# A change to a kernel

A Trainium2 kernel in raw Bass. Each change is traced through the code before it is run; then its result is given, and at the end why.

## The inputs

From the reference program:

~~~python
D_MODEL = 1024
BATCH = 1
SEQ = 512
DEPTH = 1
N_META = 16
GRID_W = 64
Q_BLOCK = 128
ROPE_THETA = 10000.0
MLA_HEADS = 4
Q_LORA = 256
KV_LORA = 128
NOPE_DIM = 128
ROPE_DIM = 64
V_DIM = 128
QK_DIM = NOPE_DIM + ROPE_DIM
GQA_HEADS = 4
GQA_KV_HEADS = 2
GQA_DIM = 128
AXIAL_HALF = GQA_DIM // 2
MLA_WIDTH = MLA_HEADS * V_DIM
GQA_WIDTH = GQA_HEADS * GQA_DIM
MIX_WIDTH = MLA_WIDTH + GQA_WIDTH
IN_SPLITS = (Q_LORA, KV_LORA, ROPE_DIM, GQA_HEADS * GQA_DIM, GQA_KV_HEADS * GQA_DIM, GQA_KV_HEADS * GQA_DIM)
IN_COLS = sum(IN_SPLITS)
IN_OFFSETS = tuple(int(o) for o in np.cumsum(IN_SPLITS)[:-1])
N_EXPERTS = 32
TOP_K = 4
D_FF = D_MODEL
SWIGLU_LIMIT = 7.0
SWIGLU_ALPHA = 1.702
RMS_EPS = 1e-6
LN_EPS = 1e-5
DEEPNORM_ALPHA = (2.0 * DEPTH) ** 0.25
DEEPNORM_BETA = (8.0 * DEPTH) ** -0.25
CHUNK = 64
N_PREV_CHUNKS = 8
BAND = (N_PREV_CHUNKS + 1) * CHUNK
HEAD_DIM = 64
H_A = 8
H_B = 4
V_DIM_B = 2 * HEAD_DIM
W_A = H_A * HEAD_DIM
QK_B = H_B * 2 * HEAD_DIM
REL_CLIP = 128
def setup_inputs(seed=0):
    out = dict(first_inputs(seed))
    for name, value in second_inputs(seed + 1).items():
        if name != "x":
            out[name + "_2"] = value
    return out
def setup_inputs(seed=0):
    import zlib
    import numpy as np
    out = dict(_drawn_inputs(seed))
    spreads = {}
    factors = {'b_router': 3.862,
     'b_gate_up': 8.0,
     'b_down': 5.836,
     'b_gate_2': 6.491,
     'rel_bias_2': 3.876,
     'lambda_q1_2': 8.0,
     'lambda_k1_2': 8.0,
     'lambda_q2_2': 64.0,
     'lambda_k2_2': 51.616,
     'subln_g_2': 5.459,
     'ln1_b_2': 2.712,
     'ln2_b_2': 2.797}
    for name, (base, spread) in spreads.items():
        noise = np.random.default_rng([zlib.crc32(name.encode()), seed]).standard_normal(out[name].shape)
        drawn = base * np.exp(spread * noise) if base else spread * noise
        out[name] = __import__('jax').numpy.asarray(drawn.astype(out[name].dtype))
    for name, factor in factors.items():
        out[name] = (out[name] * factor).astype(out[name].dtype)
    return out
~~~

## The kernel

This version passes the check below. Parts that the changes do not touch are left out, as marked.

~~~python
import math
from contextlib import ExitStack
import concourse.bass as bass
from concourse import mybir
F32 = mybir.dt.float32
I32 = mybir.dt.int32
U32 = mybir.dt.uint32
F32R = mybir.dt.float32r
ALU = mybir.AluOpType
ACT = mybir.ActivationFunctionType
AX = mybir.AxisListType
P = 128
D = 1024
KD = D // P
S = 512
NT = S // P
META = 16
L = S + META
LH = L // 2
QLORA, KVLORA, ROPE, NOPE, VDIM = 256, 128, 64, 128, 128
HM = 4
HG, HKV = 4, 2
ZQA, ZKVA, ZKPE, ZQG, ZKG, ZVG = 0, 256, 384, 448, 960, 1216
ZCOLS = 1472
QK = NOPE + ROPE
# ... lines 26 to 36 left out
BW = 2048
CH = 12
CS = 6
# ... lines 40 to 47 left out
DH = 64
# ... lines 49 to 54 left out
CHAINS = {
# ... lines 56 to 59 left out
                     ("prefix_psum", 1), ("gT_psum", 1), ("base_psum", 8), ("extra_psum", 1), ("over_psum", 4), ("va2_psum", 4), ("qa2_psum", 4),
                     ("ka2_psum", 4), ("qb2_psum", 4), ("kb2_psum", 4), ("vb2_psum", 4),
                     ("mix2_psum", 8), ("ff2_psum", 16)],
    "scores_psum": [("s_psum", 32), ("sa_psum", 32), ("sb_psum", 32)],
    "probs_psum": [("pT_psum", 32), ("pTa_psum", 32), ("pTb_psum", 16)],
    "heads_psum": [("o_ready", 32), ("oa_psum", 32), ("ob_psum", 16)],
    "sums_psum": [("ss_psum", 11), ("logits_psum", 4), ("y_psum", 2), ("sum_psum", 8), ("gate0_psum", 8)],
    "turned_act": [("hT_act", 4), ("oT_hi", 8), ("h1T_act", 4), ("y_hi", 2), ("x2T_hi", 8), ("o2T_hi", 8), ("m_hi", 8), ("x3T_hi", 8),
                   ("ff_hi", 32)],
    "turned_dve": [("hT_dve", 5), ("h1T_dve", 4), ("x2T_lo", 8), ("m_lo", 8), ("x3T_lo", 8), ("ff_lo", 32)],
    "copied_act": [("z_raw", 14), ("vg_raw", 5), ("qr_raw", 4), ("qn_out", 4), ("v_out", 5), ("va2_out", 4),
# ... lines 71 to 77 stand in the diff
    "ln_gb": [(f"ln{n}_gb", 32) for n in range(5)],
    "misc_act": [("sines", 2), ("gate_exp", 4), ("lam_exp", 1), ("rows_out", 2), ("count_out", 1), ("prefix_out", 2), ("gT_out", 1)],
    "partner_dve": [("rope_sin", 14), ("rope2_sin", 8)],
# ... lines 81 to 87 stand in the diff
                  ("gates_listed", 1), ("over_named", 4), ("over_added", 4), ("over_listed", 3)],
    "routing_pool": [("sel_made", 1), ("bias_one", 1), ("sel_b_made", 1), ("extras", 1),
# ... lines 90 to 101 stand in the diff
    _at = 0
    for _signal, _count in _signals:
        BASE[_signal] = (_sem, _at)
        _at += _count
def plan_block2():
    ff = [(kind, 4 * half + c) for half in range(2) for kind in ("ff1", "ff2") for c in range(4)]
    return ([("in", c) for c in (2, 0, 1, 3, 4, 5, 6, 7)] + [("a", 0), ("in", 8), ("in", 9), ("b", 0), ("out", 0), ("out", 1)] + ff)
def build(nc, A, out):
    ctx = ExitStack()
    with ctx:
        def sb(name, shape, dt=F32):
# ... lines 113 to 122 left out
        PS = ctx.enter_context(nc.psum_tensor("PS", [P, 8, 512], F32))
# ... lines 124 to 127 left out
        ring_parts = nc.alloc_sbuf_tensor_at("ring_parts", [P, 2 * CS * BW], F32R, offset=ring_at)
# ... lines 129 to 157 left out
        def part(at, *shape, parts=P):
            return v(at, *shape, parts=parts, of=act_parts)
        HN = v(0, 5, D)
        HT = v(5120, KD, L)
        qnT = v(5120, HM, S)
        knT = v(7168, HM, L)
        qaT = v(9344, 2, S)
        kvaT = v(10368, L)
        kpe, kpe_all = v(10896, L, parts=ROPE), v(10896, L)
        qgT = v(11424, HG, S)
        kgT = v(13472, HKV, L)
# ... lines 169 to 174 stand in the diff
        cosM, sinM = v(22752, L, parts=ROPE), v(23280, L, parts=ROPE)
        cosG, sinG = v(23808, L), v(24336, L)
        rb = v(24864, 2, L)
        t1b = v(25920, L)
        kpe_sin = [v(4624, LH, parts=ROPE), v(11776, LH, parts=ROPE, of=ring)]
        lnG, lnB = v(22752, D), v(23776, D)
        gqa_rows, partner_rows = v(11424, HG * S + HKV * L), ring[:, 8192:8192 + HG * S + HKV * L]
        qg_partner = partner_rows[:, 0:HG * S].rearrange("p (h s) -> p h s", h=HG)
        kg_partner = partner_rows[:, HG * S:].rearrange("p (h s) -> p h s", h=HKV)
        w_in_s = ring[:, 0:KD * ZCOLS].rearrange("p (k c) -> p k c", k=KD)
        w_in_lo = ring_parts[:, 0:KD * ZCOLS].rearrange("p (k c) -> p k c", k=KD)
# ... lines 186 to 188 left out
        def w_in_hi(a, b):
            first, last, at = next(x for x in W_IN_PLACES if x[0] <= a < x[1])
            w = last - first
            return ring_parts[:, at:at + KD * w].rearrange("p (k c) -> p k c", k=KD)[:, :, a - first:b - first]
        x_hi = [part(at, L) for at in (14528, 15056, 15584, 16112, 18368, 18896, 19424, 4096)]
        x_lo = part(5120, KD, L)
        oThi = ring_parts[:, 8192:8192 + KD * S].rearrange("p (k s) -> p k s", k=KD)
        oTlo = [part(9216, 4, S), part(22528, 4, S)]
# ... lines 197 to 199 left out
        w_o_lo = ring_parts[:, 12288:20480].rearrange("p (k c) -> p k c", k=KD)
        w_o_hi = [part(at, D) for at in (5120, 6144, 7168, 8192, 14528, 15552, 18368, 19392)]
# ... lines 202 to 239 left out
        GT = part(5120, NT, P, parts=3 * E)
        Gf3 = part(5744, NT, 3 * E)
        bd3 = part(3072, D, parts=3 * E)
# ... lines 243 to 247 left out
        aThi, aTlo = part(4096, 2, 4 * T), part(5120, 2, 4 * T)
        bias2 = part(6144, D)
        bgu, bias_signed = v(0, D), v(1024, D)
        sel_b, selall_b = part(7168, P), v(7296, ITEMS + 1)
        xThi, xTlo = part(8192, KD, T), part(9216, KD, T)
        xg = v(10240, D)
        selall = v(11264, ITEMS + 1)
        sel = part(11312, P)
        slot_gate = v(11440, ITEMS + 1)
        ln2G, ln2B = v(8192, D), v(9216, D)
        places_last = part(10240, NT, P)
        place_of = small[:, 47:48]
        yhi, ylo = part(20480, D), part(21504, D)
        W1 = [ring[:, c * BW:(c + 1) * BW] for c in range(CH)]
        W1lo = [nc.alloc_sbuf_tensor_at(f"low{c}", [P, BW], F32R, offset=ring_at + 4 * BW * c)[:, :] for c in range(CH)]
        W1hi = [part(12288 + c * BW, BW) for c in range(CS)]
# ... lines 264 to 279 left out
        W2lo = [ring_parts[:, i * SW:(i + 1) * SW] for i in range(NW)]
        W2hi = [ring_parts[:, (NW + i) * SW:(NW + i + 1) * SW] for i in range(NH)]
        X2hi = part(4096, KD, S)
        X2lo = ring_parts[:, (NW + NH) * SW:].rearrange("p (k s) -> p k s", k=KD)
        o2hi = [part(14336, 4, S), part(16384, 4, S)]
        o2lo = [part(12288, 4, S), part(20480, 4, S)]
        G2 = v(8192, KD, S)
        M2 = v(22528, KD, S)
        mhi, mlo = part(8192, KD, S), part(22528, KD, S)
        hid = v(16384, FF // P // 2, S)
        hhi, hlo = part(8192, FF // P // 2, S), part(16384, FF // P // 2, S)
# ... lines 291 to 320 left out
        def past(name, value):
            on, base = BASE.get(name, (name, 0))
            return sem[on], base + value
        def signal(name, by=1):
            given[name] = given.get(name, 0) + by
            return sem[BASE.get(name, (name, 0))[0]]
# ... lines 327 to 335 left out
        def _(eng):
# ... lines 337 to 341 left out
            def mm(o, lhsT, rhs, first=True, last=True, **kw):
                return eng.matmul(o, lhsT, rhs, start=first, stop=last, **kw)
# ... lines 344 to 373 left out
            zb = [(ZQA, P, 0, S), (ZQA + P, P, 0, S), (ZKVA, P, 0, LH), (ZKVA, P, LH, L),
                  (ZKPE, ROPE, 0, LH), (ZKPE, ROPE, LH, L)]
            zb += [(ZQG + h * P, P, 0, S) for h in range(HG)]
            zb += [(ZKG + j * P, P, a, a + LH) for j in range(HKV) for a in (0, LH)]
# ... lines 378 to 413 left out
            def sum_squares(j):
                eng.wait_ge(*past("squared", j + 2))
                w = S if j == 0 or 3 <= j < 7 else LH
# ... lines 417 to 422 left out
            def partner(n):
                if n < 2:
                    eng.wait_ge(*past("z_raw", 6))
                    eng.wait_ge(*past("mats_in", 16))
                    m, src, w = permG[0:ROPE, 0:ROPE], kpe[:, n * LH:(n + 1) * LH], LH
                else:
                    eng.wait_ge(*past("qr_raw", n - 1))
                    m, src, w = permG[0:ROPE, 0:ROPE], qrT[:, n - 2, :], S
# ... lines 431 to 447 left out
            for t in range(5):
# ... lines 449 to 454 left out
                wh, rows = w_in_hi(ZVG, ZCOLS), slice(t * P, t * P + n)
                for k in range(KD):
                    mm(PS[0:n, b, 0:HKV * VDIM], x_hi[k][:, rows], wh[:, k, :], k == 0, False)
                    mm(PS[0:n, b, 0:HKV * VDIM], x_hi[k][:, rows], w_in_lo[:, k, ZVG:ZCOLS], False, False)
                    ins = mm(PS[0:n, b, 0:HKV * VDIM], x_lo[:, k, rows], wh[:, k, :], False, k == KD - 1)
# ... lines 460 to 464 left out
            for h in range(HM):
# ... lines 466 to 468 left out
                for k in range(2):
                    ins = mm(PS[0:ROPE, b, :], wqb[:, k, h * QK + NOPE:(h + 1) * QK], qaT[:, k, :], k == 0, k == 1)
                ins.then_inc(put("qr_psum", b), 1)
            for h in range(HM):
# ... lines 473 to 481 left out
            for h in range(HM):
                for a in range(2):
                    b = next_bank()
                    eng.wait_ge(*free[b])
                    free[b] = past("kn_out", 2 * h + a + 1)
                    ins = mm(PS[:, b, 0:LH], wkvb[:, h * 256:h * 256 + NOPE], kvaT[:, a * LH:(a + 1) * LH])
                    ins.then_inc(put("kn_psum", b), 1)
            wv = wkvb.rearrange("p (h c) -> p h c", h=HM)[:, :, NOPE:]
            for t in range(5):
                n = P if t < NT else META
                b = next_bank()
                eng.wait_ge(*free[b])
                free[b] = past("v_out", t + 1)
                mm(PS[0:n, b, :].rearrange("p (h c) -> p h c", h=HM), kvaT[:, t * P:t * P + n], wv).then_inc(
                    put("v_psum", b), 1)
# ... lines 497 to 507 stand in the diff
                    b = next_bank()
                    eng.wait_ge(*free[b])
                    free[b] = past("prob", u + 1)
# ... lines 511 to 517 stand in the diff
            def turn_probs(u):
                eng.wait_ge(*past("prob", u + 1))
                b0 = next_bank()
                eng.wait_ge(*free[b0])
                free[b0] = past("pT_out", 2 * u + 1)
                b1 = next_bank()
                eng.wait_ge(*free[b1])
                free[b1] = past("pT_out", 2 * u + 2)
                for j in range(4):
                    eng.transpose(PS[:, b0, j * P:(j + 1) * P], Pb[:, u % 2, j * P:(j + 1) * P], ident)
                eng.transpose(PS[0:META, b1, 0:P], Pb[:, u % 2, 4 * P:L], ident).then_inc(put("pT_psum", b1), 1)
# ... lines 529 to 535 stand in the diff
                eng.wait_ge(*free[b])
                free[b] = past("o_out", u + 1)
                for j in range(5):
                    g = (h - HM) // 2
                    val = V[:, j, h * P:(h + 1) * P] if h < HM else Vg[:, j, g * P:(g + 1) * P]
                    ins = mm(PS[:, b, 0:P], PTb[:, u % 2, j * P:(j + 1) * P], val, j == 0, j == 4)
                ins.then_inc(put("o_ready", b), 1)
            def turn_heads1(g, t):
                eng.wait_ge(*past("o_out", 16 * (g + 1)))
                turn([O[:, t, (4 * g + j) * P:(4 * g + j + 1) * P] for j in range(4)], "oT_psum",
                     ("oT_out", NT * g + t + 1))
            U = (HM + HG) * NT
            for u in range(U + 2):
                if u == HM * NT:
                    eng.wait_ge(*past("rope_done", 14))
# ... lines 551 to 574 left out
            def project(g, t):
                eng.wait_ge(*past("oT_out", NT * g + t + 1))
                rows = slice(t * P, (t + 1) * P)
                for hf in range(2):
# ... lines 579 to 582 left out
                    for k in range(4 * g, 4 * g + 4):
                        if t == 0 and hf == 0:
                            eng.wait_ge(*past("wo_low", k + 1))
                        mm(PS[:, b, :], oThi[:, k, rows], w_o_hi[k][:, cols], k == 4 * g, False)
                        mm(PS[:, b, :], oThi[:, k, rows], w_o_lo[:, k, cols], False, False)
                        ins = mm(PS[:, b, :], oTlo[g][:, k - 4 * g, rows], w_o_hi[k][:, cols], False, k == 4 * g + 3)
# ... lines 589 to 683 left out
            def bf3(banks, lhs, c, kk, first, last, place=None, halves=range(2)):
                hi = W1hi[c % CS if place is None else place]
# ... lines 686 to 701 left out
            def bias(block, late=False, more=False):
                which = (sel, sel_b)[block]
                for q in range(4):
                    rows, first = slice(32 * q, 32 * q + 32), not (late and q < 2 or more)
                    ins = mm(PS[:, q, :], which[rows, :], bias2[rows, block * 512:(block + 1) * 512], first,
# ... lines 707 to 876 left out
            def product(b, w, cols, x, rows, nk, tokens_first=False, piece=None):
                for k in piece or range(nk):
                    wk, xk = [p[:, k, cols] for p in w], [p[:, k, rows] for p in x]
# ... lines 880 to 909 left out
            for c, name in enumerate(("qa2", "ka2"), 1):
                w = slot(c)
                for f in range(4):
                    b = next_bank()
                    eng.wait_ge(*free[b])
                    free[b] = past(f"{name}_out", f + 1)
                    product(b, w, block_of(f), X2, ALL, KD).then_inc(put(f"{name}_psum", b), 1)
            def beside(n):
# ... lines 918 to 920 left out
                if n % 2 == 0:
                    eng.wait_ge(*free[b])
                    free[b] = past(f"{name}_out" if g < 12 else "gate0_raw", f + 1 if g < 16 else f + 5)
# ... lines 924 to 929 left out
            def scores_a(q):
# ... lines 931 to 935 left out
                for e in range(2):
                    rows = slice(DH * e, DH * (e + 1))
                    mm(PS[:, e, 0:n], qa2[rows, pair, t * P:(t + 1) * P], ka2[rows, pair, 0:n]).then_inc(
# ... lines 939 to 960 left out
            for name in ("qa2", "ka2", "va2"):
                eng.wait_ge(*past(f"{name}_out", 4))
# ... lines 963 to 1001 left out
            def turn_heads(g):
                for t in range(NT):
# ... lines 1004 to 1006 left out
                    free[b] = past("o2T_lo", NT * g + t + 1)
# ... lines 1008 to 1025 left out
            for br_ in range(2):
# ... lines 1027 to 1033 left out
                eng.wait_ge(*past("o2T_lo", NT * (br_ + 1)))
                w = slot(8 + 3 * br_)
                for f in range(KD):
                    b = next_bank()
                    eng.wait_ge(*free[b])
                    free[b] = past(f"branch{br_}_out", f + 1)
# ... lines 1040 to 1070 left out
            def hidden_block(n, b, w, rows):
                for k in range(KD):
                    ins = mm3(PS[:, b, rows], [p[:, k, block_of(n % 4)] for p in w], [p[:, k, rows] for p in X2],
# ... lines 1074 to 1120 left out
        def _(eng):
# ... lines 1122 to 1132 left out
            for t in range(NT):
                eng.dma_start(HN[:, t, :], A["x"][0, t * P:(t + 1) * P, :]).then_inc(signal(f"x{t}_in", 16), 16)
# ... lines 1135 to 1141 left out
            eng.dma_start(lnB, A["ln_emb_b"].rearrange("(o d) -> o d", o=1).to_broadcast([P, D])).then_inc(
                signal("ln0_gb", 16), 16)
            eng.dma_start(gq[:, :], A["gain_columns"]).then_inc(signal("gains_in", 16), 16)
            eng.dma_start(wqb, A["w_q_b"][0].rearrange("(k p) c -> p k c", p=P)).then_inc(signal("wq_in", 16), 16)
            eng.dma_start(wkvb, A["w_kv_b"][0]).then_inc(signal("wq_in", 16), 16)
            eng.wait_ge(*past("h0_scaled", NT))
            eng.dma_start(v(22752, 2, L, parts=ROPE), A["c_rope_m"]).then_inc(signal("rope_in", 16), 16)
            eng.dma_start(v(23808, 2, L), A["c_rope_g"]).then_inc(signal("rope_in", 16), 16)
            eng.wait_ge(*past("z_psum", 14))
            eng.wait_ge(*past("vg_psum", 5))
            eng.wait_ge(*past("normed", 11))
# ... lines 1153 to 1162 stand in the diff
            eng.dma_start(ln1B, A["ln1_b"].to_broadcast([P, D])).then_inc(signal("ln1_gb", 16), 16)
            for m, name in enumerate(("q1", "k1", "q2", "k2")):
                eng.dma_start(lamv[:, m, :], A[f"lambda_{name}_2"].to_broadcast([P, DH])).then_inc(
                    signal("lam_in", 16), 16)
            eng.dma_start(subg, A["subln_g_2"].rearrange("o p -> p o")).then_inc(signal("lam_in", 16), 16)
            eng.dma_start(bgc[:, :], A["gate_bias_columns"]).then_inc(signal("bgc_in", 16), 16)
            eng.dma_start(wr, A["w_router"][0].rearrange("(k p) c -> p k c", p=P)).then_inc(
                signal("router_in", 16), 16)
            eng.dma_start(br, A["b_router"].to_broadcast([P, E])).then_inc(signal("router_in", 16), 16)
            for m in range(3):
                eng.dma_start(bd[m * E:(m + 1) * E, :], A["b_down"][0]).then_inc(signal("router_in", 16), 16)
# ... lines 1174 to 1225 left out
            def load_sums(t):
                eng.dma_start(XN[:, t, :], acc_d[t * P:(t + 1) * P, :]).then_inc(signal(f"sum{t}_in", 16), 16)
            for n, (kind, c) in enumerate(plan_block2()):
                if n < 2:
                    eng.wait_ge(sem["gate_up_used"], final * 8 + (2 * n + 2))
                if n == 2:
                    down_loads(final + 1, LAST)
                    eng.wait_ge(sem["added"], (n_extra + E) * 16)
# ... lines 1234 to 1242 left out
                if n == NW:
                    for t in range(NT):
                        eng.wait_ge(*past("ln2_out", t + 1))
                        eng.dma_start(x2_d[t * P:(t + 1) * P, :], XN[:, t, :]).then_inc(signal(f"x2_{t}_out", 16), 16)
# ... lines 1247 to 1252 left out
                eng.dma_start(slot2(n), src[kind](c)).then_inc(signal(f"slot{n % NW}_in", 16), 16)
                if n == 11:
                    for t in range(NT):
                        eng.wait_ge(*past("o2T_psum", NT + t + 1))
                        eng.wait_ge(*past(f"x2_{t}_out", 16))
# ... lines 1258 to 1263 left out
        def _(eng):
# ... lines 1265 to 1277 left out
            def centre(n):
                t = EMBED_ORDER[n]
                rows = P if t < NT else META
                eng.wait_ge(*past("ln0_scale", n + 1))
                A_(HN[0:rows, t, :], HN[0:rows, t, :], ACT.Identity, scale=rst[0:rows, t:t + 1],
                   bias=small[0:rows, 24 + t:25 + t]).then_inc(signal("ln0_out"), 1)
            for n, t in enumerate(EMBED_ORDER):
                rows = P if t < NT else META
                eng.wait_ge(*past("ln0_var", n + 1))
                A_(std[0:rows, t:t + 1], mv[0:rows, t, 1:2], ACT.Sqrt, bias=EPS_LN[0:rows, :]).then_inc(
# ... lines 1288 to 1295 left out
            def raw(n):
# ... lines 1297 to 1300 left out
                elif n < 4:
                    A_(kvaT[:, (n - 2) * LH:(n - 1) * LH], b[:, 0:LH], ACT.Copy).then_inc(signal("z_raw"), 1)
                elif n < 6:
                    A_(kpe[:, (n - 4) * LH:(n - 3) * LH], b[0:ROPE, 0:LH], ACT.Copy).then_inc(signal("z_raw"), 1)
                elif n < 10:
                    A_(qgT[:, n - 6, :], b, ACT.Copy).then_inc(signal("z_raw"), 1)
                else:
                    j = n - 10
                    A_(kgT[:, j // 2, j % 2 * LH:(j % 2 + 1) * LH], b[:, 0:LH], ACT.Copy).then_inc(signal("z_raw"), 1)
            def rms_std(j):
                w, dim = (S, QLORA) if j == 0 else (LH, KVLORA) if j < 3 else (S, P) if j < 7 else (LH, P)
# ... lines 1312 to 1316 left out
            def square(j, n):
                w, m = (S, n) if j == 0 else (LH if j < 3 or j >= 7 else S, 0)
# ... lines 1319 to 1331 left out
            def meta_high():
                eng.wait_ge(*past("hT_dve", 5))
                for k in range(KD):
                    ins = A_(x_hi[k][:, S:L], HT[:, k, S:L], ACT.Copy)
                ins.then_inc(signal("x_high"), 1)
            for g in range(3):
                w_in_high(g)
            for k in range(KD - 1):
                x_high(k)
            raw(0)
            square(0, 0)
            x_high(KD - 1)
            meta_high()
            for g in range(3, 5):
                w_in_high(g)
            raw(1)
# ... lines 1348 to 1354 stand in the diff
                if n < 4:
                    square(n - 1, n)
            for n in range(6, 14):
                raw(n)
                square(n - 3, n)
                rms_std(n - 5)
            for t in range(5):
                n = P if t < NT else META
                eng.wait_ge(*past("vg_psum", t + 1))
                A_(Vg[0:n, t, :], bank_of("vg_psum", t + 1)[0:n, 0:HKV * VDIM], ACT.Copy).then_inc(
                    signal("vg_raw"), 1)
                if t < 2:
                    rms_std(9 + t)
            eng.wait_ge(*past("rope_done", 2))
            for h in range(HM):
                eng.wait_ge(*past("qr_psum", h + 1))
                A_(qrT[:, h, :], bank_of("qr_psum", h + 1)[0:ROPE, :], ACT.Copy).then_inc(signal("qr_raw"), 1)
# ... lines 1372 to 1380 stand in the diff
                eng.wait_ge(*past("max", u + 1))
                if u >= 2:
                    eng.wait_ge(*past("pT_psum", u - 1))
                b = where["s_psum", u + 1]
                sc = (QK if u // NT < HM else P) ** -0.5
                A_(Pb[:, u % 2, :].rearrange("p (a k) -> p a k", a=2), PS[:, b - 1:b + 1, 0:LH], ACT.Exp,
                          bias=small[:, u % 2:u % 2 + 1], scale=sc, accum_out=small[:, 4 + u % 4:5 + u % 4]).then_inc(
                              signal("prob"), 1)
            def out_heads(u):
                h, t = u // NT, u % NT
                eng.wait_ge(*past("inv", u + 1))
# ... lines 1392 to 1400 left out
            def heads_std(g):
                A_(std[:, 4 * g:4 * g + 4], small[:, 16 + 4 * g:20 + 4 * g], ACT.Sqrt, scale=1.0 / 512,
                   bias=EPS_1).then_inc(signal("o_std"), 1)
# ... lines 1404 to 1410 left out
            U = (HM + HG) * NT
# ... lines 1412 to 1446 left out
            def turned_tile(t):
# ... lines 1448 to 1451 left out
                eng.dma_start(h1_d[t * P:(t + 1) * P, :], H1[:, t, :]).then_inc(signal(f"h1_{t}_out", 16), 16)
# ... lines 1453 to 1500 left out
            def take_product(i):
                eng.wait_ge(sem["down_used"], 4 * i)
                eng.wait_ge(sem["added"], 16 * i - 16)
# ... lines 1504 to 1580 left out
            def split_weights(n):
                eng.wait_ge(*past(f"slot{n % NW}_in", 16 * (n // NW + 1)))
# ... lines 1583 to 1585 left out
            def split_piece(n, m):
                cols = slice(m * SW // PIECES, (m + 1) * SW // PIECES)
                if m == 0:
                    eng.wait_ge(*past(f"slot{n % NW}_in", 16 * (n // NW + 1)))
# ... lines 1590 to 1598 left out
            def keep(name, f):
                eng.wait_ge(*past(f"{name}_psum", f + 1))
                A_(kept[name][:, f, :], bank_of(f"{name}_psum", f + 1), ACT.Copy,
                   scale=DH ** -0.5 if name == "qa2" else 1.0).then_inc(signal(f"{name}_out"), 1)
# ... lines 1603 to 1633 left out
            def out_a(q):
# ... lines 1635 to 1637 left out
                if q == 0:
                    for t_ in range(NT):
                        eng.wait_ge(*past(f"x2_{t_}_out", 16))
# ... lines 1641 to 1644 left out
            def partner_rows2(m):
                x = (qb2, kb2)[m]
                eng.wait_ge(*past(("qb2_out", "kb2_out")[m], 4))
                if m == 0:
                    for t in range(NT):
                        eng.wait_ge(*past(f"x2_{t}_out", 16))
# ... lines 1651 to 1653 left out
                for at in (0, DH):
                    for a, b in ((0, 8), (8, 0)):
                        eng.dma_start(sinb[at + b:at + b + 8], x[at + a:at + a + 8]).then_inc(
                            signal(f"partners{m}_in", 16), 16)
# ... lines 1658 to 1709 left out
            A_(small[:, 48:64], small[:, 48:64], ACT.Sqrt, scale=1.0 / P, bias=EPS_2).then_inc(signal("ob_std"), 1)
# ... lines 1711 to 1755 left out
        def _(eng):
# ... lines 1757 to 1765 left out
            def normalise(X, G, n_ln, t):
# ... lines 1767 to 1771 left out
                ts(x, x, mv[0:n, t, 0:1], rst[0:n, t:t + 1], ALU.subtract, ALU.mult).then_inc(signal("dve_step"), 1)
# ... lines 1773 to 1775 left out
            def affine(X, G, B, n_ln, t, pieces=1, to=None):
                n = P if t < NT else META
                parts_ = [X[0:n, t, m * D // pieces:(m + 1) * D // pieces] for m in range(pieces)]
                ends = [(X if to is None else to)[0:n, t, m * D // pieces:(m + 1) * D // pieces] for m in range(pieces)]
# ... lines 1780 to 1783 left out
                for x, g in zip(parts_, gains):
                    stt(x, x, mv[0:n, t, 0:1], g, ALU.subtract, ALU.mult).then_inc(signal("dve_step"), 1)
# ... lines 1786 to 1788 left out
                for o, x, b in zip(ends, parts_, shifts):
                    stt(o, x, rst[0:n, t:t + 1], b, ALU.mult, ALU.add).then_inc(signal(f"ln{n_ln}_out"), 1)
# ... lines 1791 to 1794 left out
            def centring(n):
                t = EMBED_ORDER[n]
                rows = P if t < NT else META
                eng.wait_ge(*past("ln0_std", n + 1))
                eng.reciprocal(rst[0:rows, t:t + 1], std[0:rows, t:t + 1]).then_inc(signal("dve_step"), 1)
                eng.wait_ge(*latest("dve_step"))
                if n == 4:
                    ts(HN[:, t, :], HN[:, t, :], mv[:, t, 0:1], rst[:, t:t + 1], ALU.subtract, ALU.mult).then_inc(
                        signal("ln0_last"), 1)
                    return
                stt(small[0:rows, 24 + t:25 + t], mv[0:rows, t, 0:1], -1.0, rst[0:rows, t:t + 1], ALU.mult,
                    ALU.mult).then_inc(signal("ln0_scale"), 1)
            for n, t in enumerate(EMBED_ORDER):
                eng.wait_ge(*past(f"x{t}_in", 16))
# ... lines 1809 to 1819 left out
            def w_in_low(g):
                a, b = W_IN_SPLIT[g]
                eng.wait_ge(*past("w_in_high", g + 1))
                tt(w_in_lo[:, :, a:b], w_in_s[:, :, a:b], w_in_hi(a, b).bitcast(F32), ALU.subtract).then_inc(
# ... lines 1824 to 1827 left out
            tt(HT[:, :, S:L], bank_of("hT_psum", 9)[:, 0:KD * META].rearrange("p (k s) -> p k s", k=KD),
               across(embc[:, 0:KD]), ALU.mult).then_inc(signal("dve_step"), 1)
            eng.wait_ge(*latest("dve_step"))
            tt(HT[:, :, S:L], HT[:, :, S:L], across(embc[:, KD:2 * KD]), ALU.add).then_inc(signal("hT_dve"), 1)
            def job(j):
                if j == 0:
                    return [qaT[:, 0, :], qaT[:, 1, :]], [gq[:, 0:1], gq[:, 1:2]], 2
                if j < 3:
                    return [kvaT[:, (j - 1) * LH:j * LH]], [gq[:, 2:3]], 2 + j
# ... lines 1837 to 1839 left out
                return [kgT[:, m // 2, m % 2 * LH:(m % 2 + 1) * LH]], [gq[:, 4:5]], 4 + j
# ... lines 1841 to 1851 left out
            def rope_sine(n):
                if n < 6:
                    eng.wait_ge(*past("rope_psum", n + 1))
                    b = bank_of("rope_psum", n + 1)
                else:
                    eng.wait_ge(*past("partners_in", 64))
                if n < 2:
                    o, x, s_ = kpe_sin[n], b[0:ROPE, 0:LH], sinM[:, n * LH:(n + 1) * LH]
                elif n < 6:
                    o, x, s_ = rb[0:ROPE, n % 2, 0:S], b[0:ROPE, :], sinM[:, 0:S]
                elif n < 10:
                    o, x, s_ = rb[:, n % 2, 0:S], qg_partner[:, n - 6, :], sinG[:, 0:S]
                else:
                    a = n % 2 * LH
                    o, x, s_ = rb[:, n % 2, 0:LH], kg_partner[:, (n - 10) // 2, a:a + LH], sinG[:, a:a + LH]
                if n >= 4:
                    eng.wait_ge(*past("rope_done", n - 1))
                tt(o, x, s_, ALU.mult).then_inc(signal("rope_sin"), 1)
            for g in range(3, 5):
                w_in_low(g)
            eng.wait_ge(*past("z_psum", 2))
            eng.wait_ge(*past("x_high", KD + 1))
            for k in range(KD):
                tt(x_lo[:, k, :], HT[:, k, :], x_hi[k].bitcast(F32), ALU.subtract).then_inc(signal("x_low"), 1)
            for g in range(5, 7):
                w_in_low(g)
            for j in range(11):
                scale(j)
                if j == 8:
                    eng.wait_ge(*past("rope_in", 32))
# ... lines 1882 to 1889 stand in the diff
                    signal("kn_out"), 1)
            def row_max(u):
                eng.wait_ge(*past("s_psum", u + 1))
                b = where["s_psum", u + 1]
                if u >= 2:
                    eng.wait_ge(*past("prob", u - 1))
                sc = (QK if u // NT < HM else P) ** -0.5
                eng.tensor_reduce(small[:, 2 + u % 2:3 + u % 2], PS[:, b - 1:b + 1, 0:LH], AX.XY, ALU.max).then_inc(
                    signal("dve_step"), 1)
# ... lines 1899 to 1905 stand in the diff
                if u >= 2:
                    eng.wait_ge(*past("o_ready", u - 1))
                eng.tensor_copy(PTb[:, u % 2, 0:4 * P], PS[:, (b1 - 1) % 8, :]).then_inc(signal("pT_out"), 1)
                eng.tensor_copy(PTb[0:META, u % 2, 4 * P:5 * P], PS[0:META, b1, 0:P]).then_inc(signal("pT_out"), 1)
                if u >= 4:
                    eng.wait_ge(*past("o_out", u - 3))
                eng.reciprocal(small[:, 8 + u % 4:9 + u % 4], small[:, 4 + u % 4:5 + u % 4]).then_inc(
                    signal("inv"), 1)
            def take_heads(g, t):
                n, rows = NT * g + t + 1, slice(t * P, (t + 1) * P)
                eng.wait_ge(*past("oT_hi", n))
                tt(oTlo[g][:, :, rows], four(bank_of("oT_psum", n)), oThi[:, 4 * g:4 * g + 4, rows].bitcast(F32),
                   ALU.subtract).then_inc(signal("oT_out"), 1)
            def w_o_low(k):
                eng.wait_ge(*past("wo_high", k + 1))
                stt(w_o_lo[:, k, :], w_o_s[:, k, :], gq[:, 5 + k:6 + k], w_o_hi[k].bitcast(F32), ALU.mult,
                    ALU.subtract).then_inc(signal("wo_low"), 1)
            U = (HM + HG) * NT
            for u in range(U + 1):
# ... lines 1925 to 1928 left out
                if u < 8:
                    rope_sine(6 + u)
# ... lines 1931 to 1934 left out
            eng.wait_ge(*past("o_std", 1))
# ... lines 1936 to 1948 left out
            def chunk_low(i, c, last=False):
                eng.wait_ge(sem["high"], count_high(i, c, last))
                tt(W1lo[c], W1[c], W1hi[c % CS].bitcast(F32), ALU.subtract).then_inc(sem["low"], 1)
# ... lines 1952 to 1990 left out
            eng.wait_ge(*past("o_std", 2))
# ... lines 1992 to 2033 left out
            def rows_low(n):
                eng.wait_ge(sem["xT_high"], n + 1)
                tt(xTlo.rearrange("p k s -> p (k s)"), PS[:, 6:8, :].rearrange("p a b -> p (a b)"),
                   xThi.rearrange("p k s -> p (k s)").bitcast(F32), ALU.subtract).then_inc(sem["xT_low"], 1)
            def base(n):
                x = H1[:, n // 2, n % 2 * 512:(n % 2 + 1) * 512]
                eng.wait_ge(*past(f"h1_{n // 2}_out", 16))
# ... lines 2041 to 2055 left out
            def act_low(i, hh):
                eng.wait_ge(sem[f"aT_high{hh}"], i)
                tt(aTlo[:, hh, :], PS[:, 6 + hh, :], aThi[:, hh, :].bitcast(F32), ALU.subtract).then_inc(
# ... lines 2059 to 2139 left out
            tt(lamn, small[:, 45:46], small[:, 44:45], ALU.subtract).then_inc(signal("dve_step"), 1)
# ... lines 2141 to 2159 left out
            def last_low(kind, c):
                eng.wait_ge(sem["high"], count_last(final, kind, c))
                tt(W1lo[c], W1[c], W1hi[place_last(kind, c)].bitcast(F32), ALU.subtract).then_inc(sem["low"], 1)
# ... lines 2163 to 2183 left out
            def split_weights(n):
                eng.wait_ge(*past("w_high", PIECES * (n + 1)))
                tt(W2lo[n % NW], W2[n % NW], W2hi[n % NH].bitcast(F32), ALU.subtract).then_inc(
                    signal("w_low", PIECES), PIECES)
            def split_piece(n, m):
                cols = slice(m * SW // PIECES, (m + 1) * SW // PIECES)
                eng.wait_ge(*past("w_high", PIECES * n + m + 1))
                tt(W2lo[n % NW][:, cols], W2[n % NW][:, cols], W2hi[n % NH][:, cols].bitcast(F32), ALU.subtract).then_inc(
                    signal("w_low"), 1)
            def low(tag, XT, hi, tiles=range(NT)):
                for n in range(2 * tiles[0], 2 * tiles[-1] + 2):
# ... lines 2195 to 2197 left out
                    tt(XT[place], four(bank_of(f"{tag}_psum", n + 1)), hi[place].bitcast(F32), ALU.subtract).then_inc(
                        signal(f"{tag}_lo"), 1)
            def low_product(n):
                eng.wait_ge(*past("y_hi", n + 1))
                cols = slice(n * 512, (n + 1) * 512)
                stt(ylo[:, cols], PS[:, 4 + n, :], slot_gate[:, bass.ds(final, 1)], yhi[:, cols].bitcast(F32), ALU.mult,
                    ALU.subtract).then_inc(signal("y_lo"), 1)
# ... lines 2205 to 2208 left out
            for t in range(NT):
                eng.wait_ge(*past(f"sum{t}_in", 16))
# ... lines 2211 to 2223 left out
            def biased(q):
                pair, t = q // NT, q % NT
                n, c = (t + 1) * P, 2 * (q % 2)
                if t == 0:
                    eng.wait_ge(*past(f"bias{pair}_in", 32))
# ... lines 2229 to 2249 left out
            for q in range(UA + 1):
# ... lines 2251 to 2254 left out
                if q in ROPE_AT:
                    n = ROPE_AT.index(q)
                    eng.wait_ge(*past(f"partners{n // 4}_in", 64))
# ... lines 2258 to 2293 left out
            def scale_heads():
                eng.wait_ge(*past("ob_std", 1))
# ... lines 2296 to 2301 left out
            def heads_low(g, tiles=range(NT)):
                for t in tiles:
                    rows = o2_rows(t, g)
                    eng.wait_ge(*past("o2T_hi", NT * g + t + 1))
                    stt(o2lo[g][:, :, rows], four(bank_of("o2T_psum", NT * g + t + 1)), subg if g else 1.0,
                        o2hi[g][:, :, rows].bitcast(F32), ALU.mult, ALU.subtract).then_inc(signal("o2T_lo"), 1)
# ... lines 2308 to 2322 left out
            for br_ in range(2):
# ... lines 2324 to 2326 left out
                for f in range(KD):
                    eng.wait_ge(*past(f"branch{br_}_psum", f + 1))
                    eng.wait_ge(*past(f"gate{br_}_out", f + 1))
                    tt((M2, G2)[br_][:, f, :], bank_of(f"branch{br_}_psum", f + 1), G2[:, f, :], ALU.mult).then_inc(
                        signal(f"branch{br_}_out"), 1)
# ... lines 2332 to 2336 left out
            for f in range(KD):
                eng.wait_ge(*past("m_hi", f + 1))
                tt(mlo[:, f, :], M2[:, f, :], mhi[:, f, :].bitcast(F32), ALU.subtract).then_inc(signal("m_lo"), 1)
# ... lines 2340 to 2360 left out
            for half in range(2):
                for n in range(16):
# ... lines 2363 to 2365 left out
                    tt(hlo[:, n, :], hid[:, n, :], hhi[:, n, :].bitcast(F32), ALU.subtract).then_inc(signal("ff_lo"), 1)
# ... lines 2367 to 2378 left out
                        eng.wait_ge(*past("ff_out", 8 + n + 1))
                        stats(XN, 4, t)
                        affine(XN, ln4G, ln4B, 4, t, pieces=2)
                if half == 0:
                    split_weights(23)
        @block.gpsimd
        def _(eng):
            tt, ts = eng.tensor_tensor, eng.tensor_scalar
            def shift(X, B, n_ln, nt):
                eng.wait_ge(*past(f"ln{n_ln}_gb", 32))
                for t in range(nt):
# ... lines 2390 to 2396 stand in the diff
                ts(row, row, ALPHA, None, ALU.mult).then_inc(signal("rows_scaled"), 1)
            eng.wait_ge(*past("x_low", KD))
            eng.wait_ge(*past("rows_scaled", 2))
            for t in range(NT + 1):
                if t < NT:
                    tt(HN[:, t, :], HN[:, t, :], lnG, ALU.mult).then_inc(signal("h0_grown"), 1)
                if t:
                    eng.wait_ge(*past("h0_grown", t))
                    tt(HN[:, t - 1, :], HN[:, t - 1, :], lnB, ALU.add).then_inc(signal("h0_scaled"), 1)
            eng.wait_ge(*past("rope_in", 32))
# ... lines 2407 to 2413 stand in the diff
                    for m in range(2):
                        eng.memset(PTb[:, m, 4 * P:5 * P], 0.0).then_inc(signal("zero_rows"), 1)
                if n < 2:
                    eng.wait_ge(*past("z_raw", 6))
                    x, c = kpe[:, n * LH:(n + 1) * LH], cosM[:, n * LH:(n + 1) * LH]
                elif n < 6:
                    eng.wait_ge(*past("qr_raw", n - 1))
                    x, c = qrT[:, n - 2, :], cosM[:, 0:S]
                elif n < 10:
                    eng.wait_ge(*past("normed", n - 2))
                    x, c = qgT[:, n - 6, :], cosG[:, 0:S]
                else:
                    eng.wait_ge(*past("normed", n - 2))
                    a = n % 2 * LH
                    x, c = kgT[:, (n - 10) // 2, a:a + LH], cosG[:, a:a + LH]
                pn, w = x.shape[0], x.shape[1]
                if n:
                    eng.wait_ge(*latest("rope_done"))
# ... lines 2432 to 2434 left out
                tt(x, t1b[0:pn, 0:w], kpe_sin[n] if n < 2 else rb[0:pn, n % 2, 0:w], ALU.add).then_inc(
                    signal("rope_done"), 1)
            eng.wait_ge(*past("rope_done", 14))
            eng.wait_ge(*past("cols_in", 16))
            eng.dma_start(hank.bitcast(I32), A["positions_2"].to_broadcast([P, S])).then_inc(signal("pos_in", 16), 16)
            eng.wait_ge(*past("pos_in", 16))
# ... lines 2441 to 2446 left out
            ts(S2, S2, ROUND, None, ALU.subtract).then_inc(signal("pool_step"), 1)
            eng.wait_ge(*latest("pool_step"))
            for part in TWO_PI_PARTS:
                ts(maskb, S2, -part, None, ALU.mult).then_inc(signal("pool_step"), 1)
# ... lines 2451 to 2454 left out
            eng.wait_ge(*past("s_psum", 32))
# ... lines 2456 to 2484 left out
            for t in range(NT):
                eng.wait_ge(*past(f"h1_{t}_out", 16))
# ... lines 2487 to 2507 left out
            def count_past():
# ... lines 2509 to 2516 left out
                ts(first_item[:, LAST:E], first_item[:, LAST:E], last_at, -1.0, ALU.subtract, ALU.add).then_inc(
# ... lines 2518 to 2565 left out
            tt(Gf3[:, :, E:2 * E], Gf, Gf3[:, :, 0:E].bitcast(F32), ALU.subtract).then_inc(signal("gates_split"), 1)
            eng.wait_ge(*past("bd_high", 1))
            tt(bd3[0:E, :], bd[0:E, :], bd3[0:E, :].bitcast(F32), ALU.subtract).then_inc(signal("bd_low"), 1)
            count_past()
            def add_product(i):
# ... lines 2571 to 2575 left out
                eng.indirect_dma_start(out=acc_d, out_offset=bass.IndirectOffsetOnAxis(ap=to_c[:, 0:1], axis=0),
                                       in_=yb, in_offset=None, compute_op=ALU.add).then_inc(sem["added"], 16)
# ... lines 2578 to 2616 left out
            def rotate(n):
                name, x = ("qb2", qb2[:, n % 4, :]) if n < 4 else ("kb2", kb2[:, n % 4, :])
                eng.wait_ge(*past(f"partners{n // 4}_in", 64))
# ... lines 2620 to 2623 left out
            def load_bias(pair):
                to, src = bias_of[pair % 2], A["c_bias"][2 * pair:2 * pair + 2].rearrange("h p s -> p h s")
                eng.dma_start(to[0:DH, :, 0:S - DH], src[0:DH, :, 0:S - DH]).then_inc(signal(f"bias{pair}_in", 16), 16)
                eng.dma_start(to[DH:P], src[DH:P]).then_inc(signal(f"bias{pair}_in", 16), 16)
# ... lines 2628 to 2632 left out
            for t in range(NT):
                eng.wait_ge(*past(f"x2_{t}_out", 16))
# ... lines 2635 to 2647 left out
        for signals in CHAINS.values():
# ... lines 2649 to 2655 left out
def constants():
# ... lines 2657 to 2663 left out
    part = i.copy()
    rot = i % 64 < 16
    part[rot] = (i[rot] // 64) * 64 + (i[rot] % 64 + 8) % 16
    mats[:, 2] = eye[part]
# ... lines 2668 to 2717 left out
~~~

## The check

Each version is built for the chip and then run in the instruction-level simulator with its race detector on. The run must end, and the outputs must be finite and agree with the reference within bounds. A version can fail by a data race, a semaphore race, a deadlock, NaN or inf, wrong values, a read of memory that it has not written, or a refusal by the build. The simulator fills memory that was never written with NaN and refuses most reads of bytes that still belong to an earlier tile.

## Change 1, to the kernel above

~~~diff
--- before.py
+++ after.py
@@ -71,7 +71,7 @@
                    ("qa2_out", 4), ("ka2_out", 4), ("qb2_out", 4), ("kb2_out", 4), ("vb2_out", 4)],
     "exp_act": [("prob", 32), ("proba", 32), ("expb", 32)],
     "heads_act": [("o_out", 32), ("oa_out", 32), ("ob_raw", 16)],
-    "std_act": [("o_std", 2), ("ob_std", 1)],
+    "std_act": [("kpe_high", 1), ("qr_high", 4), ("o_std", 2), ("ob_std", 1)],
     "ln_var": [("ln0_var", 5)] + [(f"ln{n}_var", 4) for n in range(1, 5)],
     "ln_std": [("ln0_std", 5)] + [(f"ln{n}_std", 4) for n in range(1, 5)],
     "ln_out": [("ln0_out", 4)] + [(f"ln{n}_out", 4) for n in (1, 2, 3)] + [("ln4_out", 8)],
@@ -81,7 +81,7 @@
     "max_dve": [("max", 32), ("maxa", 16), ("maxb", 16)],
     "probs_dve": [("pT_out", 64), ("pTa_out", 16), ("pTb_out", 16)],
     "inv_dve": [("inv", 32), ("inva", 16), ("b_inv", 16)],
-    "turned_gains": [("oT_out", 8), ("o2T_lo", 8)],
+    "turned_gains": [("kpe_low", 1), ("qr_low", 4), ("oT_out", 8), ("o2T_lo", 8)],
     "residual_dve": [("mix", 16), ("y_lo", 2), ("summed", 8), ("mix2", 8), ("ff_out", 16)],
     "routing_dve": [("lam_dot", 2), ("tile_routed", 3 * 4), ("based", 8)],
     "lists_dve": [("first_hot", 8), ("list_hot", 8), ("bias_lo", 1), ("gated", 1), ("tokens_listed", 1), ("places_listed", 1),
@@ -90,12 +90,13 @@
                      ("gates_split", 1), ("bd_low", 1), ("extra_of", 1), ("over_made", 4)],
     "lists_act": [("token_hot", 4), ("bias_hi", 1), ("bd_high", 1), ("gates_high", 2)],
     "biased_dve": [("sa_biased", 16), ("sb_masked", 16)],
-    "added": [("pos_in", 16)],
+    "added": [("kpe_twice", 16), ("pos_in", 16)],
     "places_dve": [("placed", 4)],
     "rope_pool": [("rope_done", 14), ("rope2_done", 8)],
 }
 for _t in range(4):
-    CHAINS[f"tile{_t}_moved"] = [(f"x{_t}_in", 16), (f"h1_{_t}_out", 16),
+    CHAINS[f"tile{_t}_moved"] = [(f"x{_t}_in", 16)] + [("kpe_twice", 16)] * (_t == 0) + [
+        (f"qr{_t}_twice", 16), (f"h1_{_t}_out", 16),
                                  (f"x2_{_t}_out", 16), (f"x2_{_t}_back", 16)]
 BASE = {}
 for _sem, _signals in CHAINS.items():
@@ -169,6 +170,8 @@
         V = v(14528, 5, HM * VDIM)
         Vg = v(17088, 5, HKV * VDIM)
         qrT, qrT_all = v(18368, HM, S, parts=ROPE), v(18368, HM, S)
+        q_split = ring_parts[:, 6144:6144 + HM * S].rearrange("p (h s) -> p h s", h=HM)
+        k_split = [part(9344, L), part(4096, L)]
         Pb = v(20416, 2, L)
         PTb = v(21472, 2, 5 * P)
         sqb = v(20416, 2, 1024)
@@ -497,11 +500,11 @@
             def scores(u):
                 h, t = u // NT, u % NT
                 if u == 0:
-                    eng.wait_ge(*past("zero_rows", 4))
+                    eng.wait_ge(*past("kpe_low", 1))
                 if h < HM and t == 0:
                     eng.wait_ge(*past("qn_out", h + 1))
                     eng.wait_ge(*past("kn_out", 2 * h + 2))
-                    eng.wait_ge(*past("rope_done", 3 + h))
+                    eng.wait_ge(*past("qr_low", h + 1))
                 cur[0] += cur[0] % 2
                 cur[0] %= 8
                 for a in range(2):
@@ -511,7 +514,9 @@
                     keys = slice(a * LH, (a + 1) * LH)
                     if h < HM:
                         mm(PS[:, b, 0:LH], qnT[:, h, t * P:(t + 1) * P], knT[:, h, keys], True, False)
-                        ins = mm(PS[:, b, 0:LH], qrT_all[:, h, t * P:(t + 1) * P], kpe_all[:, keys], False, True)
+                        for part_ in k_split:
+                            ins = mm(PS[:, b, 0:LH], q_split[:, h, t * P:(t + 1) * P], part_[:, keys], False,
+                                     part_ is k_split[1])
                     else:
                         ins = mm(PS[:, b, 0:LH], qgT[:, h - HM, t * P:(t + 1) * P], kgT[:, (h - HM) // 2, keys])
                 ins.then_inc(put("s_psum", b), 1)
@@ -529,7 +534,7 @@
             def attend(u):
                 h = u // NT
                 if u == 0:
-                    eng.wait_ge(*past("zero_rows", 6))
+                    eng.wait_ge(*past("zero_rows", 4))
                     eng.wait_ge(*past("v_out", 5))
                 eng.wait_ge(*past("pT_out", 2 * u + 2))
                 b = next_bank()
@@ -1153,10 +1158,17 @@
             for at in range(0, P, 32):
                 eng.dma_start(partner_rows[at:at + 32, :], gqa_rows[at ^ 32:(at ^ 32) + 32, :]).then_inc(
                     signal("partners_in", 16), 16)
+            eng.wait_ge(*past("rope_done", 2))
+            eng.dma_start(kpe_all[ROPE:P, :], kpe).then_inc(signal("kpe_twice", 16), 16)
             eng.dma_start(w_o_s, A["w_o"][0].rearrange("(k p) c -> p k c", p=P)).then_inc(signal("wo_in", 16), 16)
+            eng.wait_ge(*past("kpe_twice", 16))
+            for h in range(HM):
+                eng.wait_ge(*past("rope_done", 3 + h))
+                eng.dma_start(qrT_all[ROPE:P, h, :], qrT[:, h, :]).then_inc(signal(f"qr{h}_twice", 16), 16)
             for c in range(3):
                 eng.dma_start(chunk_place(c), chunk_src(0, c)).then_inc(sem[f"expert_in{c}"], 16)
             eng.wait_ge(*past("rope_done", 14))
+            eng.wait_ge(*past("s_psum", HM * NT))
             eng.dma_start(chunk_place(3), chunk_src(0, 3)).then_inc(sem["expert_in3"], 16)
             eng.wait_ge(*past("o_ready", 32))
             eng.dma_start(ln1G, A["ln1_g"].to_broadcast([P, D])).then_inc(signal("ln1_gb", 16), 16)
@@ -1348,7 +1360,7 @@
             square(0, 1)
             for g in range(5, 7):
                 w_in_high(g)
-            eng.wait_ge(*past("zero_rows", 2))
+            eng.wait_ge(*past("zero_rows", 1))
             rms_std(0)
             for n in range(2, 6):
                 raw(n)
@@ -1372,9 +1384,18 @@
             for h in range(HM):
                 eng.wait_ge(*past("qn_psum", h + 1))
                 A_(qnT[:, h, :], bank_of("qn_psum", h + 1), ACT.Copy).then_inc(signal("qn_out"), 1)
-            eng.wait_ge(*past("zero_rows", 4))
+            def qr_high(h):
+                eng.wait_ge(*past(f"qr{h}_twice", 16))
+                A_(q_split[:, h, :], qrT_all[:, h, :], ACT.Copy).then_inc(signal("qr_high"), 1)
+            eng.wait_ge(*past("kpe_twice", 16))
+            A_(k_split[0], kpe_all, ACT.Copy).then_inc(signal("kpe_high"), 1)
+            qr_high(0)
+            qr_high(1)
+            eng.wait_ge(*past("zero_rows", 2))
             for t in range(5):
                 n = P if t < NT else META
+                if t in (2, 4):
+                    qr_high(1 + t // 2)
                 eng.wait_ge(*past("v_psum", t + 1))
                 A_(V[0:n, t, :], bank_of("v_psum", t + 1)[0:n, :], ACT.Copy).then_inc(signal("v_out"), 1)
             def probs(u):
@@ -1882,8 +1903,17 @@
                     for n in range(2):
                         rope_sine(n)
             eng.wait_ge(*latest("normed"))
-            for n in range(2, 6):
+            def qr_low(h):
+                eng.wait_ge(*past("qr_high", h + 1))
+                tt(q_split[ROPE:P, h, :], qrT_all[ROPE:P, h, :], q_split[ROPE:P, h, :].bitcast(F32), ALU.subtract).then_inc(
+                    signal("qr_low"), 1)
+            for n in range(2, 4):
                 rope_sine(n)
+            eng.wait_ge(*past("kpe_high", 1))
+            tt(k_split[1], kpe_all, k_split[0].bitcast(F32), ALU.subtract).then_inc(signal("kpe_low"), 1)
+            rope_sine(4)
+            qr_low(0)
+            rope_sine(5)
             for n in range(2 * HM):
                 eng.wait_ge(*past("kn_psum", n + 1))
                 eng.tensor_copy(knT[:, n // 2, n % 2 * LH:(n % 2 + 1) * LH], bank_of("kn_psum", n + 1)[:, 0:LH]).then_inc(
@@ -1899,7 +1929,9 @@
                 eng.wait_ge(*latest("dve_step"))
                 ts(small[:, u % 2:u % 2 + 1], small[:, 2 + u % 2:3 + u % 2], -sc, None, ALU.mult).then_inc(
                     signal("max"), 1)
-            eng.wait_ge(*past("zero_rows", 6))
+            for h in range(1, HM):
+                qr_low(h)
+            eng.wait_ge(*past("zero_rows", 4))
             def take_probs(u):
                 eng.wait_ge(*past("pT_psum", u + 1))
                 b1 = where["pT_psum", u + 1]
@@ -2390,7 +2422,7 @@
                     n = P if t < NT else META
                     eng.wait_ge(*past(f"ln{n_ln}_scaled", t + 1))
                     tt(X[0:n, t, :], X[0:n, t, :], B[0:n, :], ALU.add).then_inc(signal(f"ln{n_ln}_out"), 1)
-            for rows in (kpe_all, Vg[:, 4, :]):
+            for rows in (Vg[:, 4, :],):
                 eng.memset(rows, 0.0).then_inc(signal("zero_rows"), 1)
             eng.wait_ge(*past("ln0_gb", 32))
             for row in (lnG, lnB):
@@ -2407,7 +2439,7 @@
             for n in range(14):
                 if n == 2:
                     eng.wait_ge(*past("vg_psum", 5))
-                    for rows in (qrT_all[ROPE:P], V[:, 4, :]):
+                    for rows in (V[:, 4, :],):
                         eng.memset(rows, 0.0).then_inc(signal("zero_rows"), 1)
                         eng.wait_ge(*latest("zero_rows"))
                     eng.wait_ge(*past("ss_psum", 11))
~~~

### Trace

**Step 1, the diff in order.**
- `std_act`: `kpe_high` 1 and `qr_high` 4 go ahead of `o_std`.
- `turned_gains`: `kpe_low` 1 and `qr_low` 4 go ahead of `oT_out`.
- `added`: `("kpe_twice", 16)` goes ahead of `pos_in`. `tile{t}_moved`: `kpe_twice` for t = 0 and `qr{t}_twice` for all four are inserted.
- New views: `q_split` (ring words 6144 to 8192) and `k_split` (act words 9344 to 9872 and 4096 to 4624).
- PE: new waits in `scores`, two rope matmuls instead of one, and `attend` waits `zero_rows` 4.
- Sync: copies of kpe and qrT into partitions 64 to 127; chunk 3 also waits for `s_psum` 16.
- ACT: `zero_rows` waits 1 and 2, then `kpe_high` and `qr_high`.
- DVE: `kpe_low`, `qr_low` and `zero_rows` 4.
- Pool: the memsets of `kpe_all` and `qrT_all[ROPE:P]` are dropped.

**Step 2, arithmetic of the split.** After the copies, both halves of `kpe_all` hold kpe and both halves of `qrT_all` hold qr. `q_split` is high(q) in rows 0 to 63 and q minus high(q) in rows 64 to 127. `k_split[0]` is high(k) in both halves, and `k_split[1]` is the rest in both. The two 128-row products sum to (qh + ql)(kh + kl). The first matmul starts the group, and stop falls on `part_ is k_split[1]`. The values are right.

**Step 3, engine legality.** `qr_low` reads `qrT_all[ROPE:P]` and `q_split[ROPE:P]` and writes `q_split[ROPE:P]`, all starting at partition 64. The Trainium skill's VectorE page warns about two SBUF inputs starting in different quadrants; here both start in the same one. `kpe_low` starts everything at 0. Everything new outside the matmuls is in SBUF.

**Step 4, does `k_split[0]` overwrite live `qaT`?** `qaT` is 9344 to 10368, read by the qr and qn matmuls. ACT reaches `kpe_high` after `past("qn_psum", h + 1)` for h = 3, and the qn matmuls follow the qr ones on PE. The reads are over. The later `oTlo[0]` (9216 to 11264) is written after `o_out` 16, by which time the scores of units 0 to 15 are finished.

**Step 5, `k_split[1]` and `q_split`.** Words 4096 to 4624 are `x_hi[7]`, last read by the vg matmuls. ACT has waited for `vg_psum` 5 before `kpe_high`, and DVE waits for `kpe_high`. `kpe_sin[0]` begins at 4624, so it is untouched. Pool's scaling of HN stops at t = 3, word 4096. `q_split` covers part of `w_in_lo`, also dead after `vg_psum` 5. `partner_rows` starts at 8192, the end of `q_split`. Chunk 3 occupies 6144 to 8192 if `chunk_place(3)` is `W1[3]` (its body is left out), and its load now waits for `s_psum` 16. No overlap is found.

**Step 6, zero counts.** Pool gives Vg (1), V (2) and two for PTb (3, 4). ACT waits 1 and later 2; DVE and `attend` wait 4. The counts meet. The dropped memsets covered partitions 64 to 127, which `kpe_twice` and `qr{h}_twice` fill before ACT reads them.

**Step 7, a cycle among the new waits?** DVE does `rope_sine(2)` and `rope_sine(3)`, then waits for `kpe_high`. ACT needs `qn_psum` 4 and `kpe_twice`; sync needs `rope_done` 2. Those are reachable. `qr_high(0)` and `qr_high(1)` need `rope_done` 3 and 4, thus `rope_sin` 3 and 4, already issued. `qr_low(0)` then passes, and `rope_sine(5)` waits for `rope_done` 4. `qr_high(2)`, between v copies, needs `rope_done` 5 from `rope_sine(4)`; `qr_high(3)` needs 6. The v banks wait for kn copies, which DVE does after `rope_sine(5)`. No cycle appears. The PE lines 473 to 481 are left out; the printed waits do not show a dependence the other way.

**Step 8, where does `kpe_twice` live?** It is named in two chains. The builder loop resets `_at` for each chain and executes `BASE[_signal] = (_sem, _at)`. Insertion order puts `added` in the literal and `tile0_moved` in the later `for _t` loop.
- In `added`: `BASE["kpe_twice"] = ("added", 0)`, then `_at` = 16 and `BASE["pos_in"] = ("added", 16)`.
- In `tile0_moved`: `x0_in` at 0, then `BASE["kpe_twice"]` is overwritten with `("tile0_moved", 16)`, `qr0_twice` at 32, `h1_0_out` at 48.

So `signal("kpe_twice", 16)` returns `sem["tile0_moved"]`. Its own waits use that semaphore at 32, and `qr0_twice` at 48. Those agree.

**Step 9, what remains of `added`?** Does anything supply the 16 reserved ahead of `pos_in`? Pool runs:
`eng.dma_start(hank.bitcast(I32), ...).then_inc(signal("pos_in", 16), 16)`
`eng.wait_ge(*past("pos_in", 16))`
The increment takes `added` from 0 to 16. The wait is for 16 + 16 = 32. The `kpe_twice` copy raised the tile-0 semaphore instead. The other printed increments of `added` are the indirect DMAs in `add_product`, issued by Pool itself further down the same program, so they cannot come before this wait.

Before the change `pos_in` had base 0 and the wait was for 16. The absolute waits agree that only 16 is expected from this prefix: `take_product` waits `16 * i - 16`, and block 2 waits `(n_extra + E) * 16`. These have not been moved by a further 16.

**Step 10, does an end check catch it first?** The loop `for signals in CHAINS.values():` has its body left out. `given["kpe_twice"]` is 16 and both entries say 16, so a comparison of name totals would agree; what the body does is unseen. Nothing printed refuses the duplicate name.

**Step 11, consequence.** The Pool stream stops after `rope_done` 14 and the positions load. The heads may still proceed on PE, ACT and DVE, but Pool never reaches the routing or `add_product`, so `added` stays at 16. Sync's block-2 wait for `(n_extra + E) * 16` cannot be met either.

**Step 12, weighing.** The data path, lifetimes and local waits of the split hold in the printed code. The duplicated `kpe_twice` entry shifts `pos_in` by 16 without an increment behind it, on every schedule. The forecast is a hang at Pool's `pos_in` wait, with a refusal by the unseen chain check the lesser alternative.

Verdict before the run: it deadlocks (chance of passing: 4 in 100).

### Result

The version deadlocked.

~~~text
DeadlockException: Deadlock detected!
simulate(): machine quiescent with 31 timeline(s) still parked — deadlock:
  core 0 I-10936: parked on SemWait { wait: SyncWait { sync_type: semaphore, id: 221, ant_name: Some("high"), wait_mode: sem_ge_imm, wait_value: Some(1), wait_reg: None }, receive_overhead_ns: 7 }
  core 0 I-12952: parked on SemWait { wait: SyncWait { sync_type: semaphore, id: 203, ant_name: Some("added"), wait_mode: sem_ge_imm, wait_value: Some(32), wait_reg: None }, receive_overhead_ns: 35 }
[cut]
~~~

## Trying a fix

Steps 8 and 9 found it: I-12952, parked on `added` for 32, is Pool's `pos_in` wait with its base of 16. The wait on `high` for 1 is likely downstream. Dropping the stale `added` entry restores base 0 and leaves `kpe_twice` on `tile0_moved`.

~~~diff
--- before.py
+++ after.py
@@ -91,5 +91,5 @@
     "lists_act": [("token_hot", 4), ("bias_hi", 1), ("bd_high", 1), ("gates_high", 2)],
     "biased_dve": [("sa_biased", 16), ("sb_masked", 16)],
-    "added": [("kpe_twice", 16), ("pos_in", 16)],
+    "added": [("pos_in", 16)],
     "places_dve": [("placed", 4)],
     "rope_pool": [("rope_done", 14), ("rope2_done", 8)],
~~~

`pos_in` again waits for 16, which its own load supplies, and the absolute waits on `added` keep their old prefix. `kpe_twice` still counts to 32 on `tile0_moved`, ahead of `qr0_twice`. The risk is a second fault behind the hang: a race between the new split tiles and a left-out access, or the `high` wait having its own cause. The printed lifetimes and counts make that the smaller chance. Chance of passing: 85 in 100.

The patched version passed the check.

The run bears out the cause: with base 0 for `pos_in`, the version ends and its outputs agree, though it was not run on a chip. That `high` was only waiting downstream was a guess at left-out lines; it fits, since no second fault appeared. The patch cures the fault and gives up neither an overlap nor any part of the split. No other printed chain needs mending.

## Why change 1 failed

The rule is arithmetic in the kernel's own table: a name listed twice keeps only its last place in `BASE`, yet every entry moves `_at` on, so a later signal's base can count increments that go to another semaphore. Before the change `pos_in` stood alone in `added`, with base 0. A chip would be harmed too (not run): the Trainium skill's page "Debugging Trainium Hangs" counts an unsatisfiable semaphore wait among the causes of a hang.

The trace in hindsight. The forecast of the trace was right. Steps 8 and 9 decided it. Step 1 misplaces one wait: ACT's wait for `zero_rows` 2 comes after `kpe_high`, `qr_high(0)` and `qr_high(1)`, not before them; the verdict does not rest on it. One sentence of step 6 is inexact: the dropped memset of `kpe_all` covered all 128 partitions, not only 64 to 127; rows 0 to 63 are written by the `kpe` copies of `raw`, so its conclusion stands. The result settles the doubt of step 10, since the build let the duplicate name through to the simulator. Step 5 rested on the unseen body of `chunk_place`, step 7 on left-out PE lines and the unseen `next_bank`. The patched version keeps the whole split and passes, which supports steps 2 to 7 for the simulator only.

To carry over. When a change adds a named signal to a table that turns counts into semaphore bases, check that each count ahead of a later signal is really incremented on that same semaphore; a name that stands in two chains increments only the semaphore of its last entry.
